# A change to a kernel

A Trainium2 kernel in Tile for eight cores. Each change is traced through the code before it is run; then its result is given, and at the end why.

## The inputs

From the reference program:

~~~python
D_MODEL = 1024
BATCH = 1
SEQ = 512
DEPTH = 2
GRID_W = 64
CTX_LEN = 256
HEAD_DIM = 64
N_Q_HEADS = 8
N_KV_HEADS = 2
GQA_GROUP = N_Q_HEADS // N_KV_HEADS
Q_W = N_Q_HEADS * HEAD_DIM
KV_W = N_KV_HEADS * HEAD_DIM
F_GROUPS = 8
F_GROUP_DIM = 64
F_W = F_GROUPS * F_GROUP_DIM
HYB_IN = Q_W + 2 * KV_W + F_W
HYB_OUT = Q_W + F_W
ROPE_HALF = HEAD_DIM // 2
ROPE_THETA = 10000.0
Q_BLOCK = 128
CONV_DIM = D_MODEL
CONV_WIDTH = 31
FFN_DIM = 2816
FFN_CONV_WIDTH = 3
N_EVEN = (DEPTH + 1) // 2
N_ODD = DEPTH // 2
NORM_EPS = 1e-6
LN_EPS = 1e-5
kernel_name = "hybrid_fourier_gqa_conformer_dit"
_drawn_inputs = setup_float32
def setup_float32(seed: int = 0) -> dict:
    key = jax.random.key(0)
    ks = jax.random.split(key, 32)
    D = D_MODEL
    nrm = lambda k, shape, s: jax.random.normal(k, shape, jnp.float32) * s
    return {
        "x": nrm(ks[0], (BATCH, SEQ, D), 1.0),
        "c": nrm(ks[1], (BATCH, D), 1.0),
        "ctx": nrm(ks[2], (BATCH, CTX_LEN, D), 1.0),
        "c_ctx": nrm(ks[3], (D,), 1.0),
        "w_ada": nrm(ks[4], (DEPTH, D, 6 * D), D ** -0.5),
        "b_ada": nrm(ks[5], (DEPTH, 6 * D), 0.02),
        "g_mix": 1.0 + nrm(ks[6], (DEPTH, D), 0.02),
        "g_ffn": 1.0 + nrm(ks[7], (DEPTH, D), 0.02),
        "w_in_hyb": nrm(ks[8], (N_EVEN, D, HYB_IN), D ** -0.5),
        "q_gain": 1.0 + nrm(ks[9], (N_EVEN, HEAD_DIM), 0.02),
        "k_gain": 1.0 + nrm(ks[10], (N_EVEN, HEAD_DIM), 0.02),
        "w_out_hyb": nrm(ks[11], (N_EVEN, HYB_OUT, D), HYB_OUT ** -0.5),
        "w_pw1": nrm(ks[12], (N_ODD, D, 2 * CONV_DIM), D ** -0.5),
        "b_pw1": nrm(ks[13], (N_ODD, 2 * CONV_DIM), 0.02),
        "w_cdw": nrm(ks[14], (N_ODD, CONV_WIDTH, CONV_DIM), CONV_WIDTH ** -0.5),
        "b_cdw": nrm(ks[15], (N_ODD, CONV_DIM), 0.02),
        "ln_g": 1.0 + nrm(ks[16], (N_ODD, CONV_DIM), 0.02),
        "ln_b": nrm(ks[17], (N_ODD, CONV_DIM), 0.02),
        "w_pw2": nrm(ks[18], (N_ODD, CONV_DIM, D), CONV_DIM ** -0.5),
        "b_pw2": nrm(ks[19], (N_ODD, D), 0.02),
        "w_up": nrm(ks[20], (DEPTH, D, 2 * FFN_DIM), D ** -0.5),
        "w_fdw": nrm(ks[21], (DEPTH, FFN_CONV_WIDTH, 2 * FFN_DIM), FFN_CONV_WIDTH ** -0.5),
        "b_fdw": nrm(ks[22], (DEPTH, 2 * FFN_DIM), 0.02),
        "w_down": nrm(ks[23], (DEPTH, FFN_DIM, D), FFN_DIM ** -0.5),
    }
def setup_float32(seed=0):
    import zlib
    import numpy as np
    out = dict(_drawn_inputs(seed))
    spreads = {}
    factors = {'ctx': 3.195,
     'g_mix': 5.769,
     'g_ffn': 2.938,
     'q_gain': 8.0,
     'k_gain': 8.0,
     'b_pw1': 25.416,
     'b_cdw': 24.659,
     'ln_g': 43.594,
     'ln_b': 45.8,
     'b_pw2': 28.682,
     'b_fdw': 3.673}
    for name, (base, spread) in spreads.items():
        noise = np.random.default_rng([zlib.crc32(name.encode()), seed]).standard_normal(out[name].shape)
        drawn = base * np.exp(spread * noise) if base else spread * noise
        out[name] = __import__('jax').numpy.asarray(drawn.astype(out[name].dtype))
    for name, factor in factors.items():
        out[name] = (out[name] * factor).astype(out[name].dtype)
    return out
def setup_inputs():
    return {k: jnp.asarray(v).astype(jnp.bfloat16) for k, v in setup_float32(0).items()}
~~~

## The kernel

This version passes the check below. Parts that the changes do not touch are left out, as marked.

~~~python
import contextlib
import math
import numpy as np
import ml_dtypes
from concourse import mybir, bass
F32 = mybir.dt.float32
F32R = mybir.dt.float32r
BF = mybir.dt.bfloat16
ACT = mybir.ActivationFunctionType
ALU = mybir.AluOpType
AX = mybir.AxisListType
ENG = mybir.EngineType
G = [list(range(8))]
CN = [(0, 1), (1, 3), (3, 5), (5, 8)]
CR = [(0, 2), (2, 4), (4, 6), (6, 7), (7, 8)]
def input_shard_spec():
    return {}
def _rope_tables():
    inv = 1.0 / (10000.0 ** (np.arange(0, 32, 2, dtype=np.float32) / 32))
    inv = np.concatenate([inv, inv])
    row = inv[:, None] * np.arange(8, dtype=np.float32)[None]
    col = inv[:, None] * np.arange(64, dtype=np.float32)[None]
    t = np.concatenate([np.tile(row, (4, 1)), np.tile(col, (4, 1))], 1)
    return np.concatenate([np.cos(t), np.sin(t)], 1).astype(np.float32)
def _rot_t():
    r = np.zeros((128, 128), np.float32)
    for h in range(4):
        b = 32 * h
        for m in range(16):
            r[b + m, b + m + 16] = -1.0
            r[b + 16 + m, b + m] = 1.0
    return np.ascontiguousarray(r.T)
def kernel(tc, ins, outs):
# ... lines 34 to 45 left out
    i2 = np.tile(np.eye(32), (4, 2))
    bfc = nc.inline_tensor(np.concatenate([np.eye(128), np.concatenate([c64, c64], 0), bo, i2, _rot_t()], 1).astype(ml_dtypes.bfloat16), name="bfc")
    def gate_on(inst, on):
        tc.add_manual_dep(inst.ins, on.ins.name, mybir.DependencyInfo(mybir.DependencyClass.Sync, mybir.DependencyReason.DATA), reason="gate")
        return inst
    with contextlib.ExitStack() as stack:
# ... lines 52 to 55 left out
        def T(shape, dt, name, tag=None):
            return pool.tile(shape, dt, name=name, tag=tag or name)
        def TA(shape, dt, name, tag=None):
            return pool_a.tile(shape, dt, name=name, tag=tag or name)
# ... lines 60 to 65 left out
        ident = cst[:, 0:128]
# ... lines 67 to 108 left out
        def warm(n, dst):
            for _ in range(n):
                pe.matmul(dst[:], lhsT=onesb[:], rhs=wrm[:], start=True, stop=True)
        meanb = T([128, 128], BF, "meanb")
        v.memset(meanb[:], 1.0 / 1024)
        m1s = TA([128, 6], F32, "m1s")
        v.memset(m1s[:], 0.0)
        onesr = T([64, 64], F32R, "onesr")
        v.tensor_copy(out=onesr[:], in_=onesb[0:64, 0:64])
        stc = TA([128, 8, 2], F32R, "stc")
        idr = TA([128, 128], F32R, "idr")
        v.tensor_copy(out=idr[:], in_=ident)
        bor = TA([128, 128], F32R, "bor")
        v.tensor_copy(out=bor[:], in_=cst[:, 256:384])
        xt = TA([128, 8, 768], F32R, "xt")
        qk = TA([64, 512], F32R, "qk")
        kf = TA([64, 768], F32R, "kf")
        vt = TA([128, 6, 64], BF, "vt")
        cat = TA([128, 512], BF, "cat")
        vat = T([128, 128], F32, "vat")
        vbt = T([128, 96], F32, "vbt")
        vct = T([128, 2, 16], F32, "vct")
        vcq = T([128, 2, 8], F32, "vcq")
# ... lines 132 to 139 left out
        def load_up(i, T, halves):
            if len(wup) <= i:
                wup.append(T([128, 8, 704], BF, f"wu{i}"))
            uv = ins["w_up"][i].rearrange("(k p) f -> p k f", p=128)
            return [nc.sync.dma_start(out=wup[i][:, :, h * 352:h * 352 + 352], in_=uv[:, :, bass.ds(pid * 352 + h * 2816, 352)]) for h in halves]
        def load_down(i, T, on=None):
            wd = T([128, 3, 1024], BF, f"wd{i}")
            first = nc.sync.dma_start(out=wd[:, 0:2], in_=ins["w_down"][i, bass.ds(pid * 352, 256), :].rearrange("(k p) f -> p k f", p=128))
            if on:
                gate_on(first, on)
            nc.sync.dma_start(out=wd[0:96, 2], in_=ins["w_down"][i, bass.ds(pid * 352 + 256, 96), :])
            wdn.append(wd)
        def ada2(blocks, pa2, defer=False):
            nb = len(blocks)
            for i, b in enumerate(blocks):
                for k in range(8):
                    pe.matmul(pa2[:, i, :], lhsT=wa2[:, k, b * 128:b * 128 + 128], rhs=ch[:, k, 0:2], start=(k == 0), stop=(k == 7))
            def send():
                ms = T([128, nb], F32, f"m2s{nb}")
                v.tensor_reduce(out=ms[:], in_=pa2[:, 0:nb, :], axis=AX.X, op=ALU.add)
                m2 = T([128, 8, nb], F32, f"m2{nb}")
                with tc.collective(replica_groups=G, shared_outs=[m2[:]], sems=1, stream="c") as cc:
                    (recv,) = cc.sems
                    inc = cc.remote_dma_broadcast_einops(m2[:], ms[:], remote_sem=recv, repeat="R p f -> S p R f")
                    cc.wait_inc(recv, inc, acquire=[m2[:]])
                return m2
            return send if defer else send()
        with tc.psum_pool(name="psA", bufs=1) as pp:
            def P(tag, shape, dt=F32, bufs=1):
                return pp.tile(shape, dt, name=tag, tag=tag, bufs=bufs)
            def PG(name):
                return pp.tile([128, 512], F32, name=name, tag="g", bufs=2)
            def PW(name):
                return pp.tile([128, 1024], F32, name=name, tag="w", bufs=2)
            xps = {}
            def xevac(t, eng):
                if eng is v:
                    v.tensor_copy(out=xt[:, :, t * 128:(t + 1) * 128], in_=xps[t][:])
                elif eng is s:
                    s.activation(xt[:, :, t * 128:(t + 1) * 128], xps[t][:], ACT.Copy)
            def xpose(t, eng):
                tp = xps[t] = P("tp", [128, 8, 128], BF, 2)
                for k in range(8):
                    pe.transpose(tp[:, k, :], xn[:, t, k * 128:(k + 1) * 128], ident)
                xevac(t, eng)
            wps = PW("warm")[:, 0:512]
# ... lines 186 to 189 left out
            s.activation(cs[:], pva[:, 0:16], ACT.Exp, scale=-1.0)
            v.tensor_scalar(out=cs[:], in0=cs[:], scalar1=1.0, scalar2=None, op0=ALU.add)
            v.reciprocal(out=cs[:], in_=cs[:])
            v.tensor_tensor(out=cs[:], in0=cs[:], in1=pva[:, 0:16], op=ALU.mult)
            chv = ch[:].rearrange("p k (a b) -> p a k b", b=2)
            csv = cs[:].rearrange("p (a k) -> p a k", a=2)
            v.tensor_copy(out=chv[:, :, :, 0], in_=csv)
            v.tensor_tensor(out=chv[:, :, :, 1], in0=csv, in1=chv[:, :, :, 0], op=ALU.subtract)
            v.tensor_copy(out=vat[:, 0:32], in_=pva[:, 0:32])
            warm(2, wps)
# ... lines 200 to 218 left out
            with tc.collective(replica_groups=G, shared_outs=[m1[:]], sems=1) as cc:
                (recv,) = cc.sems
                inc = cc.remote_dma_broadcast_einops(m1[:], m1s[:], remote_sem=recv, repeat="R p f -> S p R f")
                cc.wait_inc(recv, inc, acquire=[m1[:]])
            m1_sent = cc.last_trigger
            gate_on(nc.sync.dma_start(out=xn[:, 4:6], in_=ins["ctx"][0].rearrange("(t p) d -> p t d", p=128)), ada)
# ... lines 225 to 328 left out
            pss = pp.tile([128, 512], F32, name="pss", tag="tp", bufs=2)
# ... lines 330 to 352 left out
            def vf(ks):
                for k in ks:
                    pe.matmul(pvf[:], lhsT=wvf[:, k, :], rhs=xt[:, k, 0:512], start=(k == 0), stop=False)
# ... lines 356 to 363 left out
            def scores(t):
                sp = sps[t] = PW("S")
                pe.matmul(sp[:, 0:512], lhsT=qk[:, t * 128:(t + 1) * 128], rhs=kf[:, 0:512], start=True, stop=True)
                pe.matmul(sp[:, 512:768], lhsT=qk[:, t * 128:(t + 1) * 128], rhs=kf[:, 512:768], start=True, stop=True)
            def rowmax(t):
                st = sts[t] = pool_a.tile([128, 4], F32, name="st", tag="st", bufs=4)
                v.reduce_max(out=st[:, 0:1], in_=sps[t][:, 0:768], axis=AX.X, negate=True)
            def expo(t):
                p = ps[t] = pool_a.tile([128, 768], BF, name="p", tag="p", bufs=4)
                s.activation(p[:], sps[t][:, 0:768], ACT.Exp, bias=sts[t][:, 0:1], accum_out=sts[t][:, 2:3])
            def norm(t):
                st = sts[t]
                v.reciprocal(out=st[:, 3:4], in_=st[:, 2:3])
                v.tensor_scalar(out=ps[t][:], in0=ps[t][:], scalar1=st[:, 3:4], scalar2=None, op0=ALU.mult)
            def ptrans(t):
                tp = tps[t] = P("tp", [128, 6, 128], BF, 2)
                for k in range(6):
                    pe.transpose(tp[:, k, :], ps[t][:, k * 128:(k + 1) * 128], ident)
            def pevac(t, eng):
                ptt = ptts[t] = pool_a.tile([128, 6, 128], BF, name="ptt", tag="ptt", bufs=3)
                if eng is v:
                    v.tensor_copy(out=ptt[:], in_=tps[t][:])
                else:
                    s.activation(ptt[:], tps[t][:], ACT.Copy)
            def values(t, po):
                for k in range(6):
                    pe.matmul(po[0:64, t * 128:(t + 1) * 128], lhsT=vt[:, k, :], rhs=ptts[t][:, k, :], start=(k == 0), stop=(k == 5))
            def fourier(tts):
                for tt in tts:
                    for w in range(2):
                        for h in range(2):
                            pe.matmul(py[64 * h:64 * h + 64, 0:256], lhsT=fu[:, tt, 64 * w:64 * w + 64], rhs=fc[:, tt, 512 * w + 256 * h:512 * w + 256 * h + 256], start=(tt == 0 and w == 0), stop=(tt == 3 and w == 1))
# ... lines 396 to 416 left out
            pvt = pp.tile([128, 8, 128], BF, name="pvt", tag="g", bufs=2)
# ... lines 418 to 453 left out
        with tc.collective(replica_groups=G, shared_outs=[catr[:]], sems=1, stream="b") as cc:
            (recv,) = cc.sems
            inc = cc.remote_dma_broadcast_einops(catr[:], cat[:].rearrange("p (s t) -> p s t", t=64), remote_sem=recv, rearrange="R p S f -> S p R f")
            cc.wait_inc(recv, inc, acquire=[catr[:]])
        m2 = m2()
        with tc.psum_pool(name="psC", bufs=1) as pp:
            def P(tag, shape, dt=F32, bufs=1):
                return pp.tile(shape, dt, name=tag, tag=tag, bufs=bufs)
            def MM(name):
                return pp.tile([128, 512], F32, name=name, tag="mm", bufs=7)
            stack_a.close()
            pool_l = stack.enter_context(tc.sbuf_pool(name="sbl", bufs=1, reuse_waits="tile"))
            def TL(shape, dt, name, tag=None, bufs=None):
                if bufs:
                    return pool_l.tile(shape, dt, name=name, tag=tag or name, bufs=bufs)
                return pool_l.tile(shape, dt, name=name, tag=tag or name)
            pwv = [MM("pwo") for _ in range(5)]
            pwd = lambda t, d: t[d // 2 if d < 7 else 4][:, (d % 2) * 64:(d % 2) * 64 + 64]
            for d in range(8):
                for r in range(8):
                    mm = pe.matmul(pwd(pwv, d), lhsT=wo[:, r, d * 128:(d + 1) * 128], rhs=catr[:, r, :], start=(r == 0), stop=(r == 7))
                    if d == 0 and r == 0:
                        got_cat = mm
                if d == 3:
                    pvs = P("mm", [128, 1024], BF, 7)
                    pe.transpose(pvs[:, 0:96], vs[:], cst[0:96, 0:96])
                    s.activation(vat[:, 32:128], pvs[:, 0:96], ACT.Copy)
            load_down(0, T, got_cat)
            mod0 = T([128, 8, 4], F32, "mod0")
            v.tensor_tensor(out=mod0[:], in0=m2[:], in1=vbt[:, 16:48].rearrange("p (r b) -> p r b", b=4), op=ALU.add)
            m0 = mod0[:].rearrange("p r b -> p (r b)")
            gate = {("mix", 0): m0[:, 0:8], ("ffn", 0): m0[:, 24:32]}
            amods = T([128, 3, 8], F32, "amods")
            bmods = [m0[:, 8:16], None, None]
            def residual(dst, src, gt, add, pn, then=None):
                sqx = TL([128, 8, 64], BF, "sqx")
                wps = MM("warm")
                for c in range(4):
                    for d in (2 * c, 2 * c + 1):
                        if gt is not None:
                            v.scalar_tensor_tensor(out=dst[:, d, :], in0=pwd(src, d), scalar=gt[:, d:d + 1], in1=add[:, d, :], op0=ALU.mult, op1=ALU.add)
                        elif c == 3:
                            v.tensor_tensor(out=dst[:, d, :], in0=pwd(src, d), in1=add[:, d, :], op=ALU.add)
                    if gt is None and c < 3:
                        v.tensor_tensor(out=dst[:, 2 * c:2 * c + 2].rearrange("p d t -> p (d t)"), in0=src[c][:, 0:128], in1=add[:, 2 * c:2 * c + 2].rearrange("p d t -> p (d t)"), op=ALU.add)
                    if c == 3 and then:
                        then()
                    s.activation(sqx[:, 2 * c:2 * c + 2], dst[:, 2 * c:2 * c + 2], ACT.Square)
                    for d in (2 * c, 2 * c + 1):
                        pe.matmul(pn[:], lhsT=onesb[:], rhs=sqx[:, d, :], start=(d == 0), stop=(d == 7))
                    if c < 2:
                        warm(1, wps)
            def norm_send(x, idx, pn, table="silu_and_others", nwarm=10):
                rs = TL([128, 64], F32, "rs")
                s.activation(rs[:], pn[:], ACT.Ln, bias=epst[:, 0:1], scale=1.0 / 1024)
                s.activation(rs[:], rs[:], ACT.Exp, scale=-0.5)
                s.preload_act_table_set(table)
                xa = TL([128, 8, 64], F32, "xa")
                v.tensor_tensor(out=xa[:], in0=x[:], in1=amods[:, idx].unsqueeze(2).to_broadcast([128, 8, 64]), op=ALU.mult)
                hss, hgs = [], []
                for c, (b, e) in enumerate(CN):
                    h1 = TL([128, e - b, 64], F32, f"h1{c}")
                    v.tensor_tensor(out=h1[:], in0=xa[:, b:e], in1=rs[:].unsqueeze(1).to_broadcast([128, e - b, 64]), op=ALU.mult)
                    hs = TL([128, e - b, 64], BF, f"hs{c}")
                    v.tensor_tensor(out=hs[:], in0=h1[:], in1=bmods[idx][:, b:e].unsqueeze(2).to_broadcast([128, e - b, 64]), op=ALU.add)
                    hss.append(hs)
                    hgs.append(TL([128, 8, (e - b) * 64], BF, f"hg{idx}_{c}", f"hg{c}"))
                wps = MM("warm")
                warm(nwarm, wps)
                with tc.collective(replica_groups=G, shared_outs=[h[:] for h in hgs], sems=4) as cc:
                    incs = [cc.remote_dma_broadcast_einops(hgs[c][:], hss[c][:].rearrange("p k t -> p (k t)"), remote_sem=cc.sems[c], repeat="R p f -> S p R f") for c in range(4)]
                    for c in range(4):
                        cc.wait_inc(cc.sems[c], incs[c], acquire=[hgs[c][:]])
                return [hgs[c][:, :, (k - b) * 64:(k - b) * 64 + 64] for c, (b, e) in enumerate(CN) for k in range(b, e)]
            def ffn(i, hv, mid=None, filler=None, extra_outs=[], tail=None):
                wu, wd = wup[i], wdn[i]
                wid = [128, 128, 96]
                act = TL([128, 3, 512], BF, f"act{i}", "ffnact")
                first = None
                wuh = wu[:].rearrange("p k (h f) -> p k h f", h=2)
                def taps(c1, pu, n_, w0, w2):
                    v.scalar_tensor_tensor(out=c1[:, 1:n_], in0=pu[:, 0:n_ - 1], scalar=w0, in1=c1[:, 1:n_], op0=ALU.mult, op1=ALU.add)
                    v.scalar_tensor_tensor(out=c1[:, 0:n_ - 1], in0=pu[:, 1:n_], scalar=w2, in1=c1[:, 0:n_ - 1], op0=ALU.mult, op1=ALU.add)
                col = lambda j, c: vct[:, j, c:c + 1]
                qc = lambda q, c: vcq[:, q, c:c + 1]
                def up_pair(j, by_piece):
                    pus = [MM("pu"), MM("pu")]
                    order = [(h, k) for b, e in CN for h in range(2) for k in range(b, e)] if by_piece else [(h, k) for h in range(2) for k in range(8)]
                    mms = [pe.matmul(pus[h][:], lhsT=wu[:, k, h * 352 + j * 128:h * 352 + j * 128 + 128], rhs=hv[k], start=(k == 0), stop=(k == 7)) for h, k in order]
                    return pus, mms[0]
                def gate_pair(j, pus, eng):
                    cc_ = []
                    for h in range(2):
                        c1 = TL([128, 512], F32, "c1", bufs=4)
                        s.activation(c1[:], pus[h][:], ACT.Identity, scale=col(j, h * 8 + i * 3 + 1), bias=col(j, h * 8 + 6 + i))
                        taps(c1[:], pus[h][:], 512, col(j, h * 8 + i * 3), col(j, h * 8 + i * 3 + 2))
                        cc_.append(c1)
                    sa = TL([128, 512], F32, "sa", bufs=2)
                    s.activation(sa[:], cc_[0][:], ACT.Silu)
                    eng.tensor_tensor(out=act[:, j, :], in0=sa[:], in1=cc_[1][:], op=ALU.mult)
                pus, first = up_pair(0, True)
                if mid:
                    mid(first)
                gate_pair(0, pus, g)
                pu5, pu6 = MM("pu"), MM("pu")
                for k in range(8):
                    for h in range(2):
                        pe.matmul(pu5[64 * h:64 * h + 64, :], lhsT=wuh[:, k, h, 256:320], rhs=hv[k], start=(k == 0), stop=(k == 7))
                for k in range(8):
                    for q in range(2):
                        for h in range(2):
                            pe.matmul(pu6[64 * q + 32 * h:64 * q + 32 * h + 32, 0:320], lhsT=wuh[:, k, h, 320:352], rhs=hv[k][:, 3 * q:3 * q + 5, :], start=(k == 0), stop=(k == 7))
                sa = TL([128, 512], F32, "sa", bufs=2)
                bb = TL([96, 512], F32, "bb")
# ... lines 568 to 578 left out
                g.tensor_tensor(out=act[0:96, 2, :], in0=sa[0:96, :], in1=bb[:], op=ALU.mult)
                pus, _ = up_pair(1, False)
                gate_pair(1, pus, v)
                if i == 0:
                    s.preload_act_table_set("natural_log_exp_and_others")
                pds = {}
                def down(d, js):
                    if d not in pds:
                        pds[d] = MM("pd")
                    for j in js:
                        w = wid[j]
                        pe.matmul(pds[d][:], lhsT=wd[0:w, j, d * 128:(d + 1) * 128], rhs=act[0:w, j, :], start=(j == 0), stop=(j == 1))
                for j in (0, 2):
                    for d in range(5):
                        down(d, (j,))
                snds = [TL([128, 8, e - b, 64], BF, f"snd{c}") for c, (b, e) in enumerate(CR)]
                rcvs = [TL([128, 8, (e - b) * 64], BF, f"rcv{i}_{c}", f"rcv{c}") for c, (b, e) in enumerate(CR)]
                where = {d: (c, d - b) for c, (b, e) in enumerate(CR) for d in range(b, e)}
                if filler:
                    filler()
                with tc.collective(replica_groups=G, shared_outs=[r[:] for r in rcvs] + extra_outs, sems=len(CR) * (2 if tail else 1), stream="b") as cc:
                    incs = []
                    def send(c):
                        incs.append(cc.remote_dma_broadcast_einops(rcvs[c][:], snds[c][:].rearrange("p s d t -> p s (d t)"), remote_sem=cc.sems[c], rearrange="R p S f -> S p R f"))
                    def recv(c):
                        cc.wait_inc(cc.sems[c], incs[c], acquire=[rcvs[c][:]])
                    pf = {}
                    for d in range(8):
                        if d == 7 and tail:
                            for c in range(3):
                                send(c)
                            recv(0)
                            pf[0] = tail[0](0, rcvs)
                        down(d, (1,) if d < 5 else (0, 2, 1))
                        gc = gate[("ffn", i)][:, d:d + 1]
                        o, pi = snds[where[d][0]][:, :, where[d][1], :], pds[d][:].rearrange("p (s t) -> p s t", t=64)
                        if d % 2 == 0:
                            v.tensor_scalar(out=o, in0=pi, scalar1=gc, scalar2=None, op0=ALU.mult)
                        else:
                            s.activation(o, pi, ACT.Copy, scale=gc)
                    for c in range(len(incs), len(CR)):
                        if c == len(CR) - 1 and tail:
                            tail[1](cc, 0, pf[0])
                        send(c)
                    for c in range(len(pf), len(CR)):
                        recv(c)
                    if tail:
                        for c in range(1, len(CR)):
                            tail[1](cc, c, tail[0](c, rcvs))
                        tail[2](cc)
                return rcvs
            x1 = TL([128, 8, 64], F32, "x1")
            pn = P("sm", [128, 64])
            residual(x1, pwv, gate[("mix", 0)], xc, pn, lambda: v.scalar_tensor_tensor(out=amods[:, 0], in0=m0[:, 16:24], scalar=1.0, in1=vat[:, 32:40], op0=ALU.add, op1=ALU.mult))
            pvc = P("mm", [128, 8, 128], BF, 7)
            for j in range(2):
# ... lines 635 to 637 left out
            for q in range(4):
                pe.transpose(pvc[32 * q:32 * q + 32, 3, 0:16], vc[:, 320:352], cst[0:16, 0:16])
            hv = norm_send(x1, 0, pn, nwarm=7)
            v.tensor_copy(out=vct[:], in_=pvc[:, 0:2, 0:16])
            for q in range(2):
# ... lines 643 to 650 left out
            nid = TL([128, 128], F32R, "nid")
            g.tensor_scalar(out=nid[:], in0=cst[:, 0:128], scalar1=-1.0, scalar2=None, op0=ALU.mult)
            u4 = TL([128, 4, 544], BF, "u4")
            g.memset(u4[:], 0.0)
            v.tensor_tensor(out=dg[:].rearrange("p h j c -> p (h j) c"), in0=vat[:, 77:109].unsqueeze(2).to_broadcast([128, 32, 32]), in1=i2t.unsqueeze(1).to_broadcast([128, 32, 32]), op=ALU.mult)
            def mid0(first):
                gate_on(nc.sync.dma_start(out=wa2[:, :, 512:1280], in_=ins["w_ada"][1, :, bass.ds(pid * 768, 768)].rearrange("(k p) f -> p k f", p=128)), first)
                pv1 = ins["w_pw1"][0].rearrange("(k p) f -> p k f", p=128)
                nc.sync.dma_start(out=wp1[:, :, 0:128], in_=pv1[:, :, bass.ds(pid * 128, 128)])
                nc.sync.dma_start(out=wp1[:, :, 128:256], in_=pv1[:, :, bass.ds(pid * 128 + 1024, 128)])
                nc.sync.dma_start(out=wp2[:], in_=ins["w_pw2"][0].rearrange("(k p) f -> p k f", p=128))
            m2b = []
            def mid02():
                m2b.append(ada2([4, 5, 6, 7, 8, 9], P("sm", [128, 10, 2])))
            rcvs = ffn(0, hv, mid=mid0, filler=mid02)
            mod1 = T([128, 8, 6], F32, "mod1")
            v.tensor_tensor(out=mod1[:], in0=m2b[0][:], in1=vbt[:, 48:96].rearrange("p (r b) -> p r b", b=6), op=ALU.add)
            m1f = mod1[:].rearrange("p r b -> p (r b)")
            gate[("mix", 1)] = m1f[:, 16:24]
            gate[("ffn", 1)] = m1f[:, 40:48]
            v.scalar_tensor_tensor(out=amods[:, 1], in0=m1f[:, 8:16], scalar=1.0, in1=vat[:, 24:32], op0=ALU.add, op1=ALU.mult)
            v.scalar_tensor_tensor(out=amods[:, 2], in0=m1f[:, 32:40], scalar=1.0, in1=vat[:, 40:48], op0=ALU.add, op1=ALU.mult)
            bmods[1], bmods[2] = m1f[:, 0:8], m1f[:, 24:32]
            gb = TL([128, 8], F32, "gb")
            v.tensor_tensor(out=gb[:], in0=gate[("mix", 1)], in1=vat[:, 64:72], op=ALU.mult)
            pgrs = []
            gbc = TL([128, 8, 128], BF, "gbc")
            g.tensor_copy(out=gbc[:], in_=gate[("mix", 1)].unsqueeze(2).to_broadcast([128, 8, 128]))
            x2 = TL([128, 8, 64], F32, "x2")
            pn = P("sm", [128, 64])
            sqx = TL([128, 8, 64], BF, "sqx")
            def sumsq(c):
                for d in range(*CR[c]):
                    pe.matmul(pn[:], lhsT=onesb[:], rhs=sqx[:, d, :], start=(d == 0), stop=(d == 7))
            for c, (b, e) in enumerate(CR):
                pr = MM("pr")
                n_ = (e - b) * 64
                for r in range(8):
                    pe.matmul(pr[:, 0:n_], lhsT=ident, rhs=rcvs[c][:, r, :], start=(r == 0), stop=(r == 7))
                v.tensor_tensor(out=x2[:, b:e], in0=pr[:, 0:n_].rearrange("p (d t) -> p d t", t=64), in1=x1[:, b:e], op=ALU.add)
                s.activation(sqx[:, b:e], x2[:, b:e], ACT.Square)
                if c > 1:
                    sumsq(c - 2)
            sumsq(len(CR) - 2)
            sumsq(len(CR) - 1)
            grow = TL([128, 1024], BF, "grow")
            for h in range(2):
                pgr = MM("pgr")
                for d in range(4):
                    pe.matmul(pgr[:, d * 128:(d + 1) * 128], lhsT=gbc[:, 4 * h + d, :], rhs=ident, start=True, stop=True)
                pgrs.append(pgr)
            hv = norm_send(x2, 1, pn, table="sigmoid_and_others", nwarm=8)
            xb = TL([128, 8, 64], F32, "xb")
            v.tensor_tensor(out=xb[:], in0=x2[:], in1=gb[:].unsqueeze(2).to_broadcast([128, 8, 64]), op=ALU.add)
            for h in range(2):
                s.activation(grow[:, 512 * h:512 * h + 512], pgrs[h][:], ACT.Copy)
            def fold(eng, rs_):
                for r in rs_:
                    eng.tensor_tensor(out=wp2[:, r, :], in0=wp2[:, r, :], in1=grow[:], op=ALU.mult)
            fold(g, (6, 7))
            fold(v, (0, 1, 2, 3))
            HV = [(0, 5), (5, 8)]
            pas, pgs = [MM("pa") for _ in HV], [MM("pg") for _ in HV]
            first = None
            for b, e in CN:
                for q, (r0, r1) in enumerate(HV):
                    for o, pt in ((128, pgs[q]), (0, pas[q])):
                        for k in range(b, e):
                            mm = pe.matmul(pt[:, 0:(r1 - r0) * 64], lhsT=wp1[:, k, o:o + 128], rhs=hv[k][:, r0:r1, :], start=(k == 0), stop=(k == 7))
                            first = first or mm
            gate_on(load_up(1, TL, (0, 1))[0], first)
            load_down(1, TL)
            wps = MM("warm")
            warm(1, wps)
            tg = TL([128, 512], F32, "tg")
            SP4 = [(12, 332), (332, 527)]
            sel = []
            for q, (r0, r1) in enumerate(HV):
                b, e = r0 * 64, r1 * 64
                s.activation(tg[:, b:e], pgs[q][:, 0:e - b], ACT.Sigmoid, bias=vat[:, 73:74])
                v.scalar_tensor_tensor(out=upd[:, 15 + b:15 + e], in0=pas[q][:, 0:e - b], scalar=vat[:, 72:73], in1=tg[:, b:e], op0=ALU.add, op1=ALU.mult)
            cv = TL([128, 512], BF, "cv")
            for q in range(2):
# ... lines 734 to 753 left out
            with tc.collective(replica_groups=G, shared_outs=[cvr[:]], sems=1, stream="b") as cc:
                (recv,) = cc.sems
                inc = cc.remote_dma_broadcast_einops(cvr[:], cv[:].rearrange("p (s t) -> p s t", t=64), remote_sem=recv, rearrange="R p S f -> S p R f")
                cc.wait_inc(recv, inc, acquire=[cvr[:]])
            sql = TL([128, 8, 64], BF, "sql")
            pl = MM("pl")
# ... lines 760 to 762 left out
            for h in range(2):
                if h == 0:
                    s.activation(sql[:, 0:4], cvr[:, 0:4], ACT.Square)
                else:
                    v.tensor_tensor(out=sql[:, 4:8], in0=cvr[:, 4:8], in1=cvr[:, 4:8], op=ALU.mult)
                for r in range(4 * h, 4 * h + 4):
                    pe.matmul(pl2[:, 0:64], lhsT=meanb[:], rhs=sql[:, r, :], start=(r == 0), stop=False)
            mu = TL([128, 64], F32, "mu")
            mu2 = TL([128, 64], F32R, "mu2")
            s.activation(mu2[:], pl[:, 0:64], ACT.Square)
            s.activation(mu[:], pl[:, 0:64], ACT.Copy)
            pe.matmul(pl2[:, 0:64], lhsT=nid[:], rhs=mu2[:], start=False, stop=True)
            xl = TL([128, 8, 64], F32, "xl")
            wide = lambda t: t.unsqueeze(1).to_broadcast([128, 4, 64])
            tall = lambda a, h: vat[:, a + 4 * h:a + 4 * h + 4].unsqueeze(2).to_broadcast([128, 4, 64])
            half = lambda t, h: t[:, 4 * h:4 * h + 4]
            var = TL([128, 64], F32, "var")
            v.tensor_scalar(out=var[:], in0=pl2[:, 0:64], scalar1=0.0, scalar2=None, op0=ALU.max)
            v.tensor_tensor(out=half(xl, 0), in0=half(cvr, 0), in1=wide(mu[:]), op=ALU.subtract)
            v.tensor_tensor(out=half(xl, 1), in0=half(cvr, 1), in1=wide(mu[:]), op=ALU.subtract)
            g.tensor_tensor(out=half(xl, 1), in0=half(xl, 1), in1=tall(48, 1), op=ALU.mult)
            v.tensor_tensor(out=half(xl, 0), in0=half(xl, 0), in1=tall(48, 0), op=ALU.mult)
            s.activation(var[:], var[:], ACT.Ln, bias=epst[:, 1:2])
            s.activation(var[:], var[:], ACT.Exp, scale=-0.5)
            s.preload_act_table_set("silu_and_others")
            for h in range(2):
                v.tensor_tensor(out=half(xl, h), in0=half(xl, h), in1=wide(var[:]), op=ALU.mult)
                v.tensor_tensor(out=half(xl, h), in0=half(xl, h), in1=tall(56, h), op=ALU.add)
            ls = TL([128, 8, 64], BF, "ls")
            wps = MM("warm")
            warm(8, wps)
            pww = [MM("pw") for _ in range(5)]
            for b, e in ((0, 2), (2, 4), (4, 8)):
                s.activation(ls[:, b:e], xl[:, b:e], ACT.Silu)
                for d in range(8):
                    for r in range(b, e):
                        pe.matmul(pwd(pww, d), lhsT=wp2[:, r, d * 128:(d + 1) * 128], rhs=ls[:, r, :], start=(r == 0 and (d % 2 == 0 or d == 7)), stop=(r == 7 and (d % 2 == 1 or d == 6)))
            s.preload_act_table_set("natural_log_exp_and_others")
            x3 = TL([128, 8, 64], F32, "x3")
            pn = P("sm", [128, 64])
            residual(x3, pww, None, xb, pn)
            hv = norm_send(x3, 2, pn)
            x3h = TL([128, 2, 8, 64], BF, "x3h")
            v.tensor_copy(out=x3h[:, 0], in_=x3[:])
            v.tensor_tensor(out=x3h[:, 1], in0=x3[:], in1=x3h[:, 0], op=ALU.subtract)
            x3t = TL([64, 1024], F32, "x3t")
            def x3_tokens():
                for hf in range(2):
                    px = MM("px")
                    for dd in range(4):
                        for e in range(2):
                            pe.matmul(px[0:64, dd * 128:(dd + 1) * 128], lhsT=x3h[:, e, hf * 4 + dd, :], rhs=ident, start=(e == 0), stop=(e == 1))
                    s.activation(x3t[:, hf * 512:(hf + 1) * 512], px[0:64, :], ACT.Copy)
            ogs = [TL([64, 8, 256], BF, f"og{c}") for c in range(4)]
            dsts = [ogs[b // 2][:, :, (b % 2) * 128:(b % 2) * 128 + (e - b) * 128] for b, e in CR]
            def final_sum(c, rcvs):
                b, e = CR[c]
                pf = MM("pf")
                for r in range(8):
                    for dd in range(e - b):
                        pe.matmul(pf[dd * 64:dd * 64 + 64, 0:128], lhsT=rcvs[c][:, r, dd * 64:(dd + 1) * 64], rhs=ident, start=(r == 0), stop=(r == 7))
                return pf
            og_incs = []
            def final_send(cc, c, pf):
                b, e = CR[c]
                ot = TL([64, (e - b) * 128], BF, f"ot{c}")
                for dd in range(e - b):
                    v.tensor_tensor(out=ot[:, dd * 128:dd * 128 + 128], in0=pf[dd * 64:dd * 64 + 64, 0:128], in1=x3t[:, (b + dd) * 128:(b + dd + 1) * 128], op=ALU.add)
                og_incs.append(cc.remote_dma_broadcast_einops(dsts[c], ot[:], remote_sem=cc.sems[len(CR) + c], repeat="R p f -> S p R f"))
            def final_recv(cc):
                for c in range(len(CR)):
                    cc.wait_inc(cc.sems[len(CR) + c], og_incs[c], acquire=[dsts[c]])
            ffn(1, hv, filler=x3_tokens, extra_outs=dsts, tail=(final_sum, final_send, final_recv))
            ov = outs[0][0].rearrange("(r p) d -> p r d", p=64)
            for c in range(4):
                (nc.sync if c % 2 == 0 else nc.scalar).dma_start(out=ov[:, :, c * 256:(c + 1) * 256], in_=ogs[c][:])
~~~

## The check

Each version is built for the chip and then run in the instruction-level simulator with its race detector on. The run must end, and the outputs must be finite and agree with the reference within bounds. A version can fail by a data race, a semaphore race, a deadlock, NaN or inf, wrong values, a read of memory that it has not written, or a refusal by the build. The simulator fills memory that was never written with NaN and refuses most reads of bytes that still belong to an earlier tile. Tile gives a tile its slot at its first write; tiles of one tag take their slots in the order in which the code first writes them, while other ready work may be reordered; a deadlock over slots is found when the kernel is built.

## Change 1, to the kernel above

~~~diff
--- before.py
+++ after.py
@@ -149,11 +149,13 @@
                 gate_on(first, on)
             nc.sync.dma_start(out=wd[0:96, 2], in_=ins["w_down"][i, bass.ds(pid * 352 + 256, 96), :])
             wdn.append(wd)
-        def ada2(blocks, pa2, defer=False):
-            nb = len(blocks)
+        def ada2m(blocks, pa2):
             for i, b in enumerate(blocks):
                 for k in range(8):
                     pe.matmul(pa2[:, i, :], lhsT=wa2[:, k, b * 128:b * 128 + 128], rhs=ch[:, k, 0:2], start=(k == 0), stop=(k == 7))
+        def ada2(blocks, pa2, defer=False):
+            nb = len(blocks)
+            ada2m(blocks, pa2)
             def send():
                 ms = T([128, nb], F32, f"m2s{nb}")
                 v.tensor_reduce(out=ms[:], in_=pa2[:, 0:nb, :], axis=AX.X, op=ALU.add)
@@ -503,7 +505,7 @@
                         pe.matmul(pn[:], lhsT=onesb[:], rhs=sqx[:, d, :], start=(d == 0), stop=(d == 7))
                     if c < 2:
                         warm(1, wps)
-            def norm_send(x, idx, pn, table="silu_and_others", nwarm=10):
+            def norm_send(x, idx, pn, table="silu_and_others", nwarm=10, fill=None):
                 rs = TL([128, 64], F32, "rs")
                 s.activation(rs[:], pn[:], ACT.Ln, bias=epst[:, 0:1], scale=1.0 / 1024)
                 s.activation(rs[:], rs[:], ACT.Exp, scale=-0.5)
@@ -518,6 +520,8 @@
                     v.tensor_tensor(out=hs[:], in0=h1[:], in1=bmods[idx][:, b:e].unsqueeze(2).to_broadcast([128, e - b, 64]), op=ALU.add)
                     hss.append(hs)
                     hgs.append(TL([128, 8, (e - b) * 64], BF, f"hg{idx}_{c}", f"hg{c}"))
+                if fill:
+                    fill()
                 wps = MM("warm")
                 warm(nwarm, wps)
                 with tc.collective(replica_groups=G, shared_outs=[h[:] for h in hgs], sems=4) as cc:
@@ -525,7 +529,7 @@
                     for c in range(4):
                         cc.wait_inc(cc.sems[c], incs[c], acquire=[hgs[c][:]])
                 return [hgs[c][:, :, (k - b) * 64:(k - b) * 64 + 64] for c, (b, e) in enumerate(CN) for k in range(b, e)]
-            def ffn(i, hv, mid=None, filler=None, extra_outs=[], tail=None):
+            def ffn(i, hv, mid=None, late=None, extra_outs=[], tail=None):
                 wu, wd = wup[i], wdn[i]
                 wid = [128, 128, 96]
                 act = TL([128, 3, 512], BF, f"act{i}", "ffnact")
@@ -584,46 +588,40 @@
                 pds = {}
                 def down(d, js):
                     if d not in pds:
-                        pds[d] = MM("pd")
+                        pds[d] = P("sm", [128, 512]) if d == 5 else MM("pd")
                     for j in js:
                         w = wid[j]
                         pe.matmul(pds[d][:], lhsT=wd[0:w, j, d * 128:(d + 1) * 128], rhs=act[0:w, j, :], start=(j == 0), stop=(j == 1))
                 for j in (0, 2):
                     for d in range(5):
                         down(d, (j,))
+                for d in (5, 6):
+                    down(d, (0, 2))
                 snds = [TL([128, 8, e - b, 64], BF, f"snd{c}") for c, (b, e) in enumerate(CR)]
                 rcvs = [TL([128, 8, (e - b) * 64], BF, f"rcv{i}_{c}", f"rcv{c}") for c, (b, e) in enumerate(CR)]
                 where = {d: (c, d - b) for c, (b, e) in enumerate(CR) for d in range(b, e)}
-                if filler:
-                    filler()
-                with tc.collective(replica_groups=G, shared_outs=[r[:] for r in rcvs] + extra_outs, sems=len(CR) * (2 if tail else 1), stream="b") as cc:
+                with tc.collective(replica_groups=G, shared_outs=[r[:] for r in rcvs] + extra_outs, sems=len(CR) * (2 if tail else 1) + (1 if late else 0), stream="b") as cc:
                     incs = []
                     def send(c):
                         incs.append(cc.remote_dma_broadcast_einops(rcvs[c][:], snds[c][:].rearrange("p s d t -> p s (d t)"), remote_sem=cc.sems[c], rearrange="R p S f -> S p R f"))
                     def recv(c):
                         cc.wait_inc(cc.sems[c], incs[c], acquire=[rcvs[c][:]])
-                    pf = {}
                     for d in range(8):
-                        if d == 7 and tail:
-                            for c in range(3):
-                                send(c)
-                            recv(0)
-                            pf[0] = tail[0](0, rcvs)
-                        down(d, (1,) if d < 5 else (0, 2, 1))
+                        down(d, (1,) if d < 7 else (0, 2, 1))
                         gc = gate[("ffn", i)][:, d:d + 1]
                         o, pi = snds[where[d][0]][:, :, where[d][1], :], pds[d][:].rearrange("p (s t) -> p s t", t=64)
                         if d % 2 == 0:
                             v.tensor_scalar(out=o, in0=pi, scalar1=gc, scalar2=None, op0=ALU.mult)
                         else:
                             s.activation(o, pi, ACT.Copy, scale=gc)
-                    for c in range(len(incs), len(CR)):
-                        if c == len(CR) - 1 and tail:
-                            tail[1](cc, 0, pf[0])
+                    for c in range(len(CR)):
                         send(c)
-                    for c in range(len(pf), len(CR)):
+                    if late:
+                        late(cc, cc.sems[-1])
+                    for c in range(len(CR)):
                         recv(c)
                     if tail:
-                        for c in range(1, len(CR)):
+                        for c in range(len(CR)):
                             tail[1](cc, c, tail[0](c, rcvs))
                         tail[2](cc)
                 return rcvs
@@ -659,23 +657,17 @@
                 nc.sync.dma_start(out=wp1[:, :, 0:128], in_=pv1[:, :, bass.ds(pid * 128, 128)])
                 nc.sync.dma_start(out=wp1[:, :, 128:256], in_=pv1[:, :, bass.ds(pid * 128 + 1024, 128)])
                 nc.sync.dma_start(out=wp2[:], in_=ins["w_pw2"][0].rearrange("(k p) f -> p k f", p=128))
-            m2b = []
-            def mid02():
-                m2b.append(ada2([4, 5, 6, 7, 8, 9], P("sm", [128, 10, 2])))
-            rcvs = ffn(0, hv, mid=mid0, filler=mid02)
-            mod1 = T([128, 8, 6], F32, "mod1")
-            v.tensor_tensor(out=mod1[:], in0=m2b[0][:], in1=vbt[:, 48:96].rearrange("p (r b) -> p r b", b=6), op=ALU.add)
-            m1f = mod1[:].rearrange("p r b -> p (r b)")
-            gate[("mix", 1)] = m1f[:, 16:24]
-            gate[("ffn", 1)] = m1f[:, 40:48]
-            v.scalar_tensor_tensor(out=amods[:, 1], in0=m1f[:, 8:16], scalar=1.0, in1=vat[:, 24:32], op0=ALU.add, op1=ALU.mult)
-            v.scalar_tensor_tensor(out=amods[:, 2], in0=m1f[:, 32:40], scalar=1.0, in1=vat[:, 40:48], op0=ALU.add, op1=ALU.mult)
-            bmods[1], bmods[2] = m1f[:, 0:8], m1f[:, 24:32]
-            gb = TL([128, 8], F32, "gb")
-            v.tensor_tensor(out=gb[:], in0=gate[("mix", 1)], in1=vat[:, 64:72], op=ALU.mult)
+            m2b = T([128, 8, 6], F32, "m2b")
+            def mid02(cc, sem):
+                pa2 = MM("pa2")
+                ada2m([4, 5, 6, 7, 8, 9], pa2[:, 0:12].rearrange("p (a b) -> p a b", b=2))
+                ms = TL([128, 6], F32, "m2s6")
+                v.tensor_reduce(out=ms[:], in_=pa2[:, 0:12].rearrange("p (a b) -> p a b", b=2), axis=AX.X, op=ALU.add)
+                inc = cc.remote_dma_broadcast_einops(m2b[:], ms[:], remote_sem=sem, repeat="R p f -> S p R f")
+                cc.wait_inc(sem, inc, acquire=[m2b[:]])
+            rcvs = ffn(0, hv, mid=mid0, late=mid02, extra_outs=[m2b[:]])
             pgrs = []
             gbc = TL([128, 8, 128], BF, "gbc")
-            g.tensor_copy(out=gbc[:], in_=gate[("mix", 1)].unsqueeze(2).to_broadcast([128, 8, 128]))
             x2 = TL([128, 8, 64], F32, "x2")
             pn = P("sm", [128, 64])
             sqx = TL([128, 8, 64], BF, "sqx")
@@ -693,6 +685,17 @@
                     sumsq(c - 2)
             sumsq(len(CR) - 2)
             sumsq(len(CR) - 1)
+            mod1 = T([128, 8, 6], F32, "mod1")
+            v.tensor_tensor(out=mod1[:], in0=m2b[:], in1=vbt[:, 48:96].rearrange("p (r b) -> p r b", b=6), op=ALU.add)
+            m1f = mod1[:].rearrange("p r b -> p (r b)")
+            gate[("mix", 1)] = m1f[:, 16:24]
+            gate[("ffn", 1)] = m1f[:, 40:48]
+            v.scalar_tensor_tensor(out=amods[:, 1], in0=m1f[:, 8:16], scalar=1.0, in1=vat[:, 24:32], op0=ALU.add, op1=ALU.mult)
+            v.scalar_tensor_tensor(out=amods[:, 2], in0=m1f[:, 32:40], scalar=1.0, in1=vat[:, 40:48], op0=ALU.add, op1=ALU.mult)
+            bmods[1], bmods[2] = m1f[:, 0:8], m1f[:, 24:32]
+            gb = TL([128, 8], F32, "gb")
+            v.tensor_tensor(out=gb[:], in0=gate[("mix", 1)], in1=vat[:, 64:72], op=ALU.mult)
+            g.tensor_copy(out=gbc[:], in_=gate[("mix", 1)].unsqueeze(2).to_broadcast([128, 8, 128]))
             grow = TL([128, 1024], BF, "grow")
             for h in range(2):
                 pgr = MM("pgr")
@@ -798,21 +801,20 @@
                     for r in range(b, e):
                         pe.matmul(pwd(pww, d), lhsT=wp2[:, r, d * 128:(d + 1) * 128], rhs=ls[:, r, :], start=(r == 0 and (d % 2 == 0 or d == 7)), stop=(r == 7 and (d % 2 == 1 or d == 6)))
             s.preload_act_table_set("natural_log_exp_and_others")
-            x3 = TL([128, 8, 64], F32, "x3")
+            x3 = TL([128, 8, 64], F32R, "x3")
             pn = P("sm", [128, 64])
             residual(x3, pww, None, xb, pn)
-            hv = norm_send(x3, 2, pn)
-            x3h = TL([128, 2, 8, 64], BF, "x3h")
-            v.tensor_copy(out=x3h[:, 0], in_=x3[:])
-            v.tensor_tensor(out=x3h[:, 1], in0=x3[:], in1=x3h[:, 0], op=ALU.subtract)
-            x3t = TL([64, 1024], F32, "x3t")
+            pxs = []
             def x3_tokens():
                 for hf in range(2):
                     px = MM("px")
                     for dd in range(4):
-                        for e in range(2):
-                            pe.matmul(px[0:64, dd * 128:(dd + 1) * 128], lhsT=x3h[:, e, hf * 4 + dd, :], rhs=ident, start=(e == 0), stop=(e == 1))
-                    s.activation(x3t[:, hf * 512:(hf + 1) * 512], px[0:64, :], ACT.Copy)
+                        pe.matmul(px[0:64, dd * 128:(dd + 1) * 128], lhsT=x3[:, hf * 4 + dd, :], rhs=idr[:], start=True, stop=True)
+                    pxs.append(px)
+            hv = norm_send(x3, 2, pn, nwarm=4, fill=x3_tokens)
+            x3t = TL([64, 1024], F32, "x3t")
+            for hf in range(2):
+                s.activation(x3t[:, hf * 512:(hf + 1) * 512], pxs[hf][0:64, :], ACT.Copy)
             ogs = [TL([64, 8, 256], BF, f"og{c}") for c in range(4)]
             dsts = [ogs[b // 2][:, :, (b % 2) * 128:(b % 2) * 128 + (e - b) * 128] for b, e in CR]
             def final_sum(c, rcvs):
@@ -832,7 +834,7 @@
             def final_recv(cc):
                 for c in range(len(CR)):
                     cc.wait_inc(cc.sems[len(CR) + c], og_incs[c], acquire=[dsts[c]])
-            ffn(1, hv, filler=x3_tokens, extra_outs=dsts, tail=(final_sum, final_send, final_recv))
+            ffn(1, hv, extra_outs=dsts, tail=(final_sum, final_send, final_recv))
             ov = outs[0][0].rearrange("(r p) d -> p r d", p=64)
             for c in range(4):
                 (nc.sync if c % 2 == 0 else nc.scalar).dma_start(out=ov[:, :, c * 256:(c + 1) * 256], in_=ogs[c][:])
~~~

### Trace

1. Hunks in order.
 - `ada2m`: the matmul loop is split out of `ada2`.
 - `norm_send`: a `fill` callback before the `warm` tile.
 - `ffn` signature: `filler` becomes `late`.
 - `down`: `pds[5]` moves to tag "sm"; d=5,6 run j=0,2 early; one more semaphore if `late`; all sends come before all receives.
 - `mid02`: `m2b` becomes a `T` tile, `pa2` takes an "mm" slot, and the send joins the ffn collective.
 - `mod1`, `amods`, `bmods`, `gb` and `gbc` move below the x2 sums.
 - `x3` becomes F32R, `x3h` is removed, and `x3_tokens` multiplies by `idr` inside `norm_send`.
 - The last `ffn` call loses its filler.

2. `ada2m`: same `wa2`, `ch` and flags. For blocks 4..9, `pa2[:, i, :]` has i=0..5, columns 2i..2i+1, so columns 0..11 of the bank, matching `pa2[:, 0:12]`. Groups run one after another (k=0..7 for each i). A later `start` clears written bits of the bank, but not data, and earlier groups are finished. The Trainium skill's PSUM page states that only bits are cleared. Closed.

3. Banks: "mm" has 7 and "sm" has 1, total 8. `P("sm", [128, 512])` in F32 is 2048 bytes, exactly one bank. In ffn(0) the previous "sm" tile is `pn` of x1, last read by the `Ln` in `norm_send`. The next is `pn` of x2, first written by `sumsq(0)`, after `pds[5]` has been evacuated by `s.activation`. In ffn(1) the previous one is `pn` of x3. The single slot rotates in code order.

4. "mm" order in the ffn: pd0..pd4 take five slots, pd6 a sixth, pd7 a seventh. The up-projection tiles are all read by `gate_pair` and the tail-chunk code (partly left out) before the second half of `down`. In ffn(0) `pa2` then takes the slot of pd0, freed by `v.tensor_scalar` at d=0. The `pr` tiles follow. No holder waits on a later one.

5. Accumulation in `down`: d=0..4 run 0, 2, then 1; d=5,6 run (0, 2) then (1,); d=7 runs (0, 2, 1). Each has `start` at j=0 and `stop` at j=1. Every d lies in its own bank, so no other group clears its bits. Closed.

6. Semaphores: ffn(0) has 5+1=6; `cc.sems[-1]` is index 5, while sends use 0..4. ffn(1) has 10; `len(CR) + c` gives 5..9, and `late` is None. Each semaphore has one increment and one wait. `extra_outs=[m2b[:]]` names the received tile. With `tail`, each c is received before `tail[0](c, rcvs)` reads it. The removed early `recv(0)` reappears in the receive loop.

7. Moved modulation: `amods[:, 1]` and `bmods[1]` are first used by `norm_send(x2, 1, ...)`, after the new place. `gbc` is written before the `pgr` matmuls, `gb` before `xb`. The x2 loop reads only `rcvs` and `x1`. `m2b` is acquired inside the ffn collective. Closed.

8. `x3` in F32R: `residual` writes it by VectorE, and `Square` and `tensor_tensor` read it. The new matmul has `lhsT=x3[:, hf*4+dd, :]`, 128x64, and `rhs=idr[:]`, 128x128, both F32R, to `px[0:64, 128dd:128dd+128]`: four single-matmul groups in one bank. Shapes and types agree. The two `px` tiles are read by ScalarE right after `norm_send`, without depending on the collective's data.

9. Who owns `idr`? `idr = TA([128, 128], F32R, "idr")`, and `TA` returns `pool_a.tile(...)`. At the start of psC stands `stack_a.close()`, followed by `pool_l = stack.enter_context(tc.sbuf_pool(name="sbl", bufs=1, reuse_waits="tile"))`. The lines that open `pool_a` are left out, but the name `stack_a` and `pool_a` tiles such as `xt`, `qk`, `p` and `ptt`, all used only before this point, show what the close ends. Do printed psC lines of the old version read any `TA` tile? `ident` and `cst` are not allocated in the printed lines; `onesb`, `wrm`, `epst` and `upd` are not either. `meanb`, `vat`, `vct` and `vcq` are `T`. `nid` is a fresh `TL` F32R tile made after the close. So the new `idr` read is the only printed `TA` access after the close.

10. Could the bytes of `idr` stay untouched? It is 128 × 4 = 512 bytes per partition. `pool_l` is opened immediately after the close, in the freed region, and holds `sqx` (1 KiB), `x1` (2 KiB), four `c1` slots (8 KiB), two `sa` slots (4 KiB), `act` (3 KiB), a second set of up and down weights, and more. Its `wu1` alone is 8 × 704 × 2 = 11264 bytes and `wd1` is 6144 bytes. Exact addresses are not printed, but this pool is large and exists to reuse that space, so an overlap with the 512 bytes is very likely.

11. What follows from the late access? A tile's release depends on all its accessors, and `reuse_waits="tile"` makes a new tile wait for the releases of the old tiles under it. The release of `idr` now depends on the eight `x3_tokens` matmuls. Those need `x3`, which needs `pww`, `ls`, `xl`, `cvr`, `x2`, `x1` and the ffn(0) tiles, all in `pool_l` or fed by it. If one of them lies over `idr`, its first write waits for the release, the release waits for the matmul, and the matmul waits for that write. This is a cycle, found at build. If the release were fixed at the close instead, the matmul would read bytes now holding a `pool_l` tile.

12. Ranking: the `idr` read after `stack_a.close()` is the one fault; every other place closes. Under releases that depend on all accessors, it shows first as a slot deadlock at build. A read of another tile's bytes is the second candidate, and an outright refusal of the released tile the third. The forecast is a failure, most likely a deadlock.

Verdict before the run: it deadlocks (chance of passing: 5 in 100).

### Result

The version deadlocked.

~~~text
concourse.bass_interp.DeadlockException: Deadlock detected!
Core 0, ins I-681, BassTilePoolBoundary (release boundary of pool sba) from kernel.py::466 deadlocked waiting for instruction I-1602, InstMatmult from kernel.py::812 to complete in instruction I-681
Core 0, ins I-681, BassTilePoolBoundary (release boundary of pool sba) from kernel.py::466 deadlocked waiting for instruction I-1603, InstMatmult from kernel.py::812 to complete in instruction I-681
Core 0, ins I-681, BassTilePoolBoundary (release boundary of pool sba) from concourse/kerne
~~~

## Trying a fix

Steps 9 to 11 found it. `I-681`, the `release boundary of pool sba`, waits for `I-1602` and `I-1603`, matmuls at line 812, evidently in `x3_tokens`; the third line is cut. `idr` must outlive `stack_a.close()`; the `T` pool supplies that without another copy.

~~~diff
--- before.py
+++ after.py
@@ -117,5 +117,5 @@
         v.tensor_copy(out=onesr[:], in_=onesb[0:64, 0:64])
         stc = TA([128, 8, 2], F32R, "stc")
-        idr = TA([128, 128], F32R, "idr")
+        idr = T([128, 128], F32R, "idr")
         v.tensor_copy(out=idr[:], in_=ident)
         bor = TA([128, 128], F32R, "bor")
~~~

With `idr` in the pool of `T`, the close of `pool_a` no longer depends on the `x3_tokens` matmuls. Before the close the 512 bytes per partition only move between pools. After it they are extra, while the removed `x3h` frees 2048 bytes. A fault that the deadlock hid, in the new "sm" and "mm" order, the sixth semaphore or the F32R product, is the remaining risk, and a small one on recount. Chance of passing: 87 in 100.

The patched version passed the check.

The run confirms that `idr` in `pool_a` caused the deadlock: that one line was changed and the version passed; the patched version was not run on a chip. The patch cures the fault and keeps the whole change. It gives up 512 bytes per partition, held after the close. A `TL` F32R identity made from `cst` after the close, as `nid` is, would be another place. The other hunks passed together, and none was tested alone. The lines that open the pool of `T` are left out; that it outlives the close rests on printed `T` tiles read later, such as `vat`, and on the passing run.

## Why change 1 failed

A tile's release depends on all the instructions that access it, and the release boundary of a closed pool waits for those accesses. The rule decides the case because the new readers in `x3_tokens` take their other operand, `x3`, from `pool_l`, which is opened after the close.

The earlier kernel was safe because its `x3_tokens` multiplied by `ident`, a view of `cst`, and no printed line after the close read `idr`. Which write behind the boundary the matmuls wait for is not shown.

On a chip. The build stops while the instructions are being ordered, so no program exists and nothing reaches a chip.

The trace in hindsight. Steps 9 and 11 decided it: the `TA` allocation, `stack_a.close()`, and the late matmul whose other operand comes from `pool_l`.

Step 12's "slot deadlock" is false in detail: the waiting instruction is the release boundary of the whole pool. Steps 10 and 11 made the cycle depend on a tile lying "over `idr`", a guess at addresses and at `reuse_waits`; the message shows no such condition on the boundary's wait. Step 9 rested on the left-out lines that open `pool_a`; the message and the passing run bear it out. Step 7's "reads only" leaves out `ident` and `onesb`, which the x2 loop also reads; neither is a moved value, so its closing holds.

The recounted 11264, 6144 and eight matmuls stand. The result settles the doubt between a deadlock and a read of released bytes. The patched version keeps the rest of the change and passed, which supports the closings of steps 2 to 8.

To carry over. When a change adds a late read of an existing tile, find the pool that the tile came from and where that pool is closed. If the reader needs work from a pool opened after that close, the closed pool's release boundary can wait on its own successors.
